# A change to a kernel

A Trainium2 kernel in Tile for eight cores. Each change is traced through the code before it is run; then its result is given, and at the end why.

## The inputs

From the reference program:

~~~python
D_MODEL = 1024
BATCH = 1
SEQ = 512
DEPTH = 1
N_MEM = 256
GRID_W = 64
HY_W = 512
NA_HEADS = 8
NA_HEAD_DIM = 64
NA_W = NA_HEADS * NA_HEAD_DIM
NA_WIN_ROWS = 8
NA_WIN_COLS = 16
SC_W = 512
XA_HEADS = 4
XA_HEAD_DIM = D_MODEL // XA_HEADS
D_FF = 2816
HY_ORDER = 2
HY_EMB = 33
HY_HIDDEN = 64
HY_FAST_DECAY = 0.3
HY_SLOW_DECAY = 1.5
HY_TARGET = 1e-2
N_BRANCH = 3
EPS = 1e-6
PROJ_W = 3 * HY_W + 3 * NA_W + 3 * SC_W + N_BRANCH * D_MODEL
kernel_name = "hybrid_hyena_natten_shortconv_encoder"
_drawn_inputs = setup_float32
def setup_float32(seed: int = 0) -> dict:
    key = jax.random.key(0)
    ks = jax.random.split(key, 24)
    def nrm(k, shape, scale):
        return jax.random.normal(k, shape, jnp.float32) * scale
    return {
        "x": nrm(ks[0], (BATCH, SEQ, D_MODEL), 1.0),
        "mem": nrm(ks[1], (BATCH, N_MEM, D_MODEL), 1.0),
        "norm_gains": 1.0 + nrm(ks[2], (DEPTH, 6, D_MODEL), 0.05),
        "mem_norm": 1.0 + nrm(ks[3], (DEPTH, D_MODEL), 0.05),
        "w_in": nrm(ks[4], (DEPTH, D_MODEL, PROJ_W), D_MODEL ** -0.5),
        "gate_bias": nrm(ks[5], (DEPTH, N_BRANCH, D_MODEL), 0.02),
        "hy_short_w": nrm(ks[6], (DEPTH, 3, 3 * HY_W), 3 ** -0.5),
        "hy_w1": nrm(ks[7], (DEPTH, HY_EMB, HY_HIDDEN), HY_EMB ** -0.5),
        "hy_b1": nrm(ks[8], (DEPTH, HY_HIDDEN), 0.02),
        "hy_w2": nrm(ks[9], (DEPTH, HY_HIDDEN, HY_HIDDEN), HY_HIDDEN ** -0.5),
        "hy_b2": nrm(ks[10], (DEPTH, HY_HIDDEN), 0.02),
        "hy_w3": nrm(ks[11], (DEPTH, HY_HIDDEN, 2 * HY_ORDER * HY_W), 0.05 * HY_HIDDEN ** -0.5),
        "hy_freq": 1.0 + nrm(ks[12], (DEPTH, 2, HY_HIDDEN), 0.05),
        "hy_bias": nrm(ks[13], (DEPTH, HY_ORDER, HY_W), 0.1),
        "na_rpb": nrm(ks[14], (DEPTH, NA_HEADS, 2 * NA_WIN_ROWS - 1, 2 * NA_WIN_COLS - 1), 0.02),
        "sc_conv_w": nrm(ks[15], (DEPTH, 3, SC_W), 3 ** -0.5),
        "w_branch": nrm(ks[16], (DEPTH, N_BRANCH, HY_W, D_MODEL), HY_W ** -0.5),
        "w_out": nrm(ks[17], (DEPTH, D_MODEL, D_MODEL), D_MODEL ** -0.5),
        "xa_wq": nrm(ks[18], (DEPTH, D_MODEL, D_MODEL), D_MODEL ** -0.5),
        "xa_wkv": nrm(ks[19], (DEPTH, D_MODEL, 2 * D_MODEL), D_MODEL ** -0.5),
        "xa_wo": nrm(ks[20], (DEPTH, D_MODEL, D_MODEL), D_MODEL ** -0.5),
        "ffn_up": nrm(ks[21], (DEPTH, D_MODEL, 2 * D_FF), D_MODEL ** -0.5),
        "ffn_conv": nrm(ks[22], (DEPTH, 3, 2 * D_FF), 3 ** -0.5),
        "ffn_down": nrm(ks[23], (DEPTH, D_FF, D_MODEL), D_FF ** -0.5),
    }
def setup_float32(seed=0):
    import zlib
    import numpy as np
    out = dict(_drawn_inputs(seed))
    spreads = {}
    factors = {'gate_bias': 8.0, 'hy_b1': 8.0, 'hy_b2': 8.0, 'hy_freq': 8.0, 'na_rpb': 26.761}
    for name, (base, spread) in spreads.items():
        noise = np.random.default_rng([zlib.crc32(name.encode()), seed]).standard_normal(out[name].shape)
        drawn = base * np.exp(spread * noise) if base else spread * noise
        out[name] = __import__('jax').numpy.asarray(drawn.astype(out[name].dtype))
    for name, factor in factors.items():
        out[name] = (out[name] * factor).astype(out[name].dtype)
    return out
def setup_inputs():
    return {k: jnp.asarray(v).astype(jnp.bfloat16) for k, v in setup_float32(0).items()}
~~~

## The kernel

This version passes the check below. Parts that the changes do not touch are left out, as marked.

~~~python
import math
import ml_dtypes
import numpy as np
import concourse.bass as bass
from concourse import mybir
BF = mybir.dt.bfloat16
F32 = mybir.dt.float32
ALU = mybir.AluOpType
ACT = mybir.ActivationFunctionType
AX = mybir.AxisListType
G = [list(range(8))]
EPS = 1e-6
MAGIC = 12582912.0
ALL = ("core_a", "core_b", "hbm")
PAIR = ("core_a", "core_b")
W0 = (0, 8, 24, 32)
def input_shard_spec():
    return {
        "gate_bias": (None, None, ALL),
        "hy_bias": (None, None, ALL),
        "na_rpb": (None, ALL, None, None),
        "sc_conv_w": (None, None, ALL),
        "xa_wq": (None, "hbm", PAIR),
        "xa_wo": (None, PAIR, "hbm"),
        "ffn_down": (None, ALL, None),
    }
def _consts():
    i = np.arange(512)
    ang = np.pi * np.outer(2 * i + 1, 2 * i + 1) / 2048.0
    dft = np.stack([np.cos(ang), np.sin(ang)]).reshape(2, 4, 128, 512).transpose(2, 0, 1, 3)
    dft = np.ascontiguousarray(dft.reshape(128, 4096)).astype(ml_dtypes.bfloat16)
    w = np.pi * (2 * i + 1) / 1024.0
    cw = (np.cos(w / 2) / 512).reshape(4, 128).T
    sw = (np.sin(w / 2) / 512).reshape(4, 128).T
    fcst = np.ascontiguousarray(np.concatenate([cw, sw, -cw], 1)).astype(np.float32)
    f32 = np.float32
    t = np.linspace(0.0, 1.0, 512, dtype=f32)[:, None]
    ww = (2.0 * math.pi * np.arange(512, dtype=f32)[:, None] / 512).astype(f32)
    f = np.linspace(1e-4, 15, 16, dtype=f32)[None, :]
    z = np.concatenate([t, np.cos(f * ww), -np.sin(f * ww)], -1).astype(f32)
    zh = z.astype(ml_dtypes.bfloat16)
    zl = (z - zh.astype(f32)).astype(ml_dtypes.bfloat16)
    z66 = np.ascontiguousarray(np.concatenate([zh.T, zl.T], 1))
    deltas = np.abs(np.linspace(math.log(1e-2) / 1.5, math.log(1e-2) / 0.3, 512, dtype=f32))
    dec = np.exp(-t * deltas[None, :]).astype(f32)
    dec = np.ascontiguousarray(dec.reshape(4, 128, 8, 64).transpose(2, 1, 0, 3).reshape(8, 128, 256))
    ident = np.eye(128, dtype=f32)
    masks = np.zeros((3, 8, 16, 8, 32), f32)
    for n, ti in enumerate((0, 1, 3)):
        c = 16 * ti + np.arange(16)
        cs = np.clip(c - 8, 0, 48)
        kc = W0[ti] + np.arange(32)
        ok = (kc[None] >= cs[:, None]) & (kc[None] < cs[:, None] + 16)
        masks[n] = np.where(ok, 0.0, -1e30)[None, :, None, :]
    masks = masks.reshape(3, 128, 256)[:, ::-1].transpose(1, 0, 2).reshape(128, 768)
    cpk = np.ascontiguousarray(np.concatenate([ident, masks, ident[::-1]], 1)).astype(ml_dtypes.bfloat16)
    return dft, fcst, z66, dec, cpk
def kernel(tc, ins, outs):
    nc = tc.nc
    V, S, T, P, SY = nc.vector, nc.scalar, nc.tensor, nc.gpsimd, nc.sync
    dft_d, fc_d, z_d, dec_d, cpk_d = _consts()
    dft_d = nc.inline_tensor(dft_d, name="c_dft")
    fc_d = nc.inline_tensor(fc_d, name="c_fc")
    z_d = nc.inline_tensor(z_d, name="c_z")
    dec_d = nc.inline_tensor(dec_d, name="c_dec")
    cpk_d = nc.inline_tensor(cpk_d, name="c_pk")
    scr2 = nc.dram_tensor("rpb_win", [3, 16, 480], BF)
    scr = nc.dram_tensor("rpb_pad", [15, 64], BF)
    pid = SY.partition_id()
    ds = bass.ds
    from contextlib import ExitStack
    with ExitStack() as es:
        main_pool = es.enter_context(tc.sbuf_pool(name="sb", bufs=1))
        wk2 = es.enter_context(tc.sbuf_pool(name="wk", bufs=2))
        es2 = ExitStack()
        pp = [
            es2.enter_context(tc.psum_pool(name="ps", bufs=4)),
            es2.enter_context(tc.psum_pool(name="tpp", bufs=4)),
        ]
        cur = [es2.enter_context(tc.sbuf_pool(name="early", bufs=1))]
        def sb(shape, dt=BF, name=None):
            return cur[0].tile(shape, dt, name=name)
        def msb(shape, dt=BF, name=None):
            return main_pool.tile(shape, dt, name=name)
        def mm():
            return pp[0].tile([128, 512], F32, name="mm")
        def tp():
            return pp[1].tile([128, 1024], BF, name="tp")
        x_sb = sb([128, 4, 1024], name="x_sb")
        xr = ins["x"][0].rearrange("(t p) n -> p t n", p=128)
        for t in range(4):
            S.dma_start(out=x_sb[:, t, :], in_=xr[:, t, :])
        dft = sb([128, 2, 4, 512], name="dft")
        dfr = dft_d[:, :].rearrange("p (a k f) -> p a k f", a=2, k=4)
        for a in range(2):
            S.dma_start(out=dft[:, a], in_=dfr[:, a])
        S.preload_act_table(ACT.Sqrt)
        w_in = ins["w_in"][0].rearrange("(k p) n -> p k n", p=128)
        def load_w(name, cols, width, off):
            w = sb([128, 8, len(cols) * width], name=name)
            for n, c in enumerate(cols):
                SY.dma_start(out=w[:, :, n * width : (n + 1) * width], in_=w_in[:, :, ds(off + c, width)])
            return w
        warmt = msb([128, 512], name="warmt")
        P.memset(warmt[:], 0)
        pad = sb([15, 64], name="pad")
# ... lines 107 to 111 left out
        SY.dma_start(out=ident_t[:], in_=cpk_d[:, 0:128])
        ident = ident_t[:]
        zt = sb([33, 2, 512], name="zt")
        SY.dma_start(out=zt[:], in_=z_d[:, :].rearrange("p (a t) -> p a t", a=2))
        w1s = sb([33, 64], name="w1s")
        SY.dma_start(out=w1s[:], in_=ins["hy_w1"][0])
        prf = sb([4, 2, 64], name="prf")
        for n, nm in ((0, "hy_b1"), (1, "hy_b2")):
            SY.dma_start(out=prf[n : n + 1], in_=ins[nm][:, :].unsqueeze(1).to_broadcast([1, 2, 64]))
        SY.dma_start(out=prf[2:4], in_=ins["hy_freq"][0].unsqueeze(1).to_broadcast([2, 2, 64]))
        prow = msb([54, 128], name="prow")
        V.memset(prow[:], 0)
        SY.dma_start(out=prow[0:48, :], in_=ins["norm_gains"][0].rearrange("a (k p) -> (a k) p", p=128))
        hs = ins["hy_short_w"][0].rearrange("a (g c) -> a g c", g=3)
        SY.dma_start(out=prow[48:51, :].rearrange("a (g c) -> a g c", g=2), in_=hs[:, 0:2, ds(o64, 64)])
        SY.dma_start(out=prow[51:54, 0:64], in_=hs[:, 2, ds(o64, 64)])
        wT0 = load_w("wT0", (0, 512), 64, o64)
        w2b = sb([128, 64], name="w2b")
        SY.dma_start(out=w2b[0:64, :], in_=ins["hy_w2"][0])
        SY.dma_start(out=w2b[64:128, :], in_=ins["hy_w2"][0])
        w3 = sb([128, 4, 64], name="w3")
        for hf in range(2):
            SY.dma_start(
# ... lines 135 to 137 left out
        SY.dma_start(out=dec[:], in_=dec_d[ds(pid, 1), :, :].rearrange("o p (t c) -> p (o t) c", t=4))
        wT1 = load_w("wT1", (1536, 2048), 64, o64)
        brow = sb([1, 128], name="brow")
        SY.dma_start(out=brow[:], in_=ins["hy_bias"][:, :, :].rearrange("o a c -> o (a c)"))
        fcst = sb([128, 12], F32, name="fcst")
        SY.dma_start(out=fcst[:], in_=fc_d[:, :])
        wnv = load_w("wnv", (2560,), 64, o64)
        mhalf = msb([128, 1], F32, name="mhalf")
        P.memset(mhalf[:], -0.5)
        epst = msb([128, 1], F32, name="epst")
        P.memset(epst[:], EPS)
        epst4 = msb([128, 1], F32, name="epst4")
        P.memset(epst4[:], 4 * EPS)
        nb = sb([128, 3, 256], name="nb")
        for n, ti in enumerate((0, 1, 3)):
            src = bass.AP(scr, W0[ti] - 16 * ti + 16, [[1, 16], [64, 15], [1, 32]])
            P.dma_start(out=scr2[n].rearrange("c (a b) -> c a b", a=15), in_=src)
        prow3 = msb([14, 128], name="prow3")
        P.memset(prow3[:], 0)
# ... lines 157 to 166 left out
        wT2 = load_w("wT2", (3584, 4096), 64, o64)
        mem = sb([128, 2, 1024], name="mem")
        SY.dma_start(out=mem[:], in_=ins["mem"][0].rearrange("(t p) n -> p t n", p=128))
        hd2 = nc.s_assert_within(pid >> 1, 0, 3) * 256
        wkv = ins["xa_wkv"][0].rearrange("(k p) n -> p k n", p=128)
        wk = sb([128, 8, 256], name="wk_sb")
        SY.dma_start(out=wk[:], in_=wkv[:, :, ds(hd2, 256)])
        wq = sb([128, 4, 256], name="wq_sb")
        SY.dma_start(out=wq[:], in_=ins["xa_wq"][0].rearrange("(k p) n -> p k n", p=128))
# ... lines 176 to 182 left out
        SY.dma_start(out=wv[:], in_=wkv[:, :, ds(hd2 + 1024, 256)])
        wo = sb([128, 2, 512], name="wo_sb")
        SY.dma_start(out=wo[:], in_=ins["xa_wo"][0].rearrange("(k p) n -> p k n", p=128))
# ... lines 186 to 200 left out
        for a in range(3):
            SY.dma_start(
                out=prow2[4 * a : 4 * a + 4, :],
                in_=fcv[a, :, ds(pid * 352, 256)].rearrange("g (j c) -> g j c", j=2),
            )
            SY.dma_start(out=prow2[12 + 2 * a : 14 + 2 * a, 0:96], in_=fcv[a, :, ds(pid * 352 + 256, 96)])
        wout = msb([128, 8, 1024], name="wout")
        SY.dma_start(out=wout[:], in_=ins["w_out"][0].rearrange("(a p) n -> p a n", p=128))
        mo = es.enter_context(tc.manual_schedule(engines={T.engine}))
        def warm(n):
            p_ = mm()
            for _ in range(n):
                T.matmul(p_[:], warmt[:, 0:128], warmt[:], start=True, stop=True)
        warm(8)
        def params(src, n):
            t_ = tp()
            T.transpose(t_[:, 0:n], src, ident[0:n, 0:n])
            g_ = msb([128, n], F32, name="gc%d" % n)
            V.tensor_copy(g_[:], t_[:, 0:n])
            return g_
        pf = params(prf[:].rearrange("p a c -> p (a c)"), 4)
        fq = sb([128, 2], F32, name="fq")
        V.tensor_scalar(fq[:], pf[:, 2:4], 1.0 / (2 * math.pi), None, op0=ALU.mult)
        bq = sb([128, 2], F32, name="bq")
        V.tensor_tensor(bq[:], pf[:, 0:2], fq[:], op=ALU.mult)
        def row_norm(src, nt, dst, tag, use_pool):
            ss = sb([128, nt], F32, name=tag + "ss")
            rs = sb([128, nt], F32, name=tag + "rs")
            for t in range(nt):
                c = slice(t, t + 1)
                junk = wk2.tile([128, 1024], BF, name="junk")
                if t % 2:
                    V.tensor_tensor_reduce(
                        junk[:], src[:, t, :], src[:, t, :], 1.0, 0.0, op0=ALU.mult, op1=ALU.add, accum_out=ss[:, c]
                    )
                else:
                    S.activation(junk[:], src[:, t, :], ACT.Square, accum_out=ss[:, c])
                if use_pool:
                    V.tensor_scalar(rs[:, c], ss[:, c], 1.0 / 1024, EPS, op0=ALU.mult, op1=ALU.add)
                    P.tensor_tensor(rs[:, c], rs[:, c], mhalf[:, 0:1], op=ALU.pow)
                else:
                    last = S.activation(rs[:, c], ss[:, c], ACT.Sqrt, scale=1.0 / 1024, bias=epst[:])
                    V.reciprocal(rs[:, c], rs[:, c])
                V.tensor_scalar(dst[:, t, :], src[:, t, :], rs[:, c], None, op0=ALU.mult)
            return None if use_pool else last
        def sin_layer(p_, col, dst):
            y = wk2.tile([128, 256], F32, name="fy")
            V.tensor_scalar(y[:], p_[:, 0:256], fq[:, col : col + 1], bq[:, col : col + 1], op0=ALU.mult, op1=ALU.add)
            n_ = wk2.tile([128, 256], F32, name="fn")
            V.tensor_scalar(n_[:], y[:], MAGIC, MAGIC, op0=ALU.add, op1=ALU.subtract)
            V.tensor_tensor(y[:], y[:], n_[:], op=ALU.subtract)
            return S.activation(dst[:], y[:], ACT.Sin, scale=6.283185)
        p2 = mm()
        for hf in range(2):
            for a in range(2):
                T.matmul(
                    p2[64 * hf : 64 * hf + 64, 0:256], w1s[:], zt[:, a, 256 * hf : 256 * hf + 256],
                    start=(a == 0), stop=(a == 1),
                )
        warm(12)
        xn = x_sb
        lastn = row_norm(x_sb, 4, xn, "x", False)
        with tc.issue_after(lastn.ins):
            S.preload_act_table(ACT.Sin)
        hT = sb([128, 8, 512], name="hT")
        h1 = sb([128, 256], F32, name="h1")
        sin_layer(p2, 0, h1)
        w2f = sb([128, 128], F32, name="w2f")
        V.memset(w2f[:], 0)
        for hf in range(2):
            q = slice(64 * hf, 64 * hf + 64)
            V.tensor_copy(w2f[q, q], w2b[q, :])
        gc = params(prow[:], 54)
        gc3 = params(prow3[:], 14)
        def gain(n):
            return gc[:, 8 * n : 8 * n + 8]
        gbh = msb([128, 3], F32, name="gbh")
        V.tensor_scalar(gbh[:], gc3[:, 8:11], 0.5, None, op0=ALU.mult)
        pairm = msb([128, 128], F32, name="pairm")
        for c in range(2):
            V.tensor_tensor(pairm[:, 64 * c : 64 * c + 64], ident[:, 0:64], ident[:, 64:128], op=ALU.add)
        hbank = [tp() for _ in range(4)]
        for t in range(4):
            for k in range(8):
                o = (k % 2) * 512 + t * 128
                T.transpose(hbank[k // 2][:, o : o + 128], xn[:, t, k * 128 : k * 128 + 128], ident)
        for k in range(8):
            src = hbank[k // 2][:, (k % 2) * 512 : (k % 2) * 512 + 512]
            if k // 2 % 2:
                S.activation(hT[:, k, :], src, ACT.Copy, scale=gc[:, k : k + 1])
            else:
                V.tensor_scalar(hT[:, k, :], src, gc[:, k : k + 1], None, op0=ALU.mult)
        p2 = mm()
        T.matmul(p2[:, 0:256], w2f[:], h1[:], start=True, stop=True)
        h2 = sb([128, 256], BF, name="h2")
        last_sin = sin_layer(p2, 1, h2)
        with tc.issue_after(last_sin.ins):
            S.preload_act_table(ACT.Exp)
        ysend = sb([128, 8, 3, 64], name="ysend")
        gsend = sb([128, 8, 3, 64], name="gsend")
        def ysl(p0, p1, b):
            return ysend[p0:p1, :, b, :]
        def proj(w, c0, c1):
            p_ = mm()
            for k in range(8):
                T.matmul(p_[0 : c1 - c0, :], w[:, k, c0:c1], hT[:, k, :], start=(k == 0), stop=(k == 7))
            return p_
        def conv3(dst, src, taps, m):
            S.activation(dst[0:m, :], src[0:m, :], ACT.Copy, scale=taps[1])
            V.scalar_tensor_tensor(dst[0:m, 1:512], src[0:m, 0:511], taps[0], dst[0:m, 1:512], op0=ALU.mult, op1=ALU.add)
            V.scalar_tensor_tensor(dst[0:m, 0:511], src[0:m, 1:512], taps[2], dst[0:m, 0:511], op0=ALU.mult, op1=ALU.add)
        diag = sb([128, 3, 128], name="diag")
        for a in range(3):
            V.tensor_scalar(diag[:, a, :], ident, gc[:, 48 + a : 49 + a], None, op0=ALU.mult)
        c0 = sb([128, 514], name="c0")
        V.memset(c0[:, 0:514:513], 0)
        pT0 = proj(wT0, 0, 128)
        S.activation(c0[:, 1:513], pT0[:], ACT.Copy)
        hd = sb([128, 4, 4, 64], F32, name="hd")
        for t2 in range(2):
            p_ = mm()
            q = slice(64 * t2, 64 * t2 + 64)
            for tt in range(2):
                T.matmul(
                    p_[:, tt * 256 : tt * 256 + 256], h2[q, tt * 128 : tt * 128 + 128],
                    w3[q].rearrange("p g c -> p (g c)"), start=True, stop=True,
                )
            for tt in range(2):
# ... lines 329 to 336 left out
        V.memset(hdv[0:1, 0, 1, :], 0)
        V.tensor_tensor(hdv[0:1, 0, 0, :], hdv[0:1, 0, 0, :], brow[:], op=ALU.add)
        pT1 = proj(wT1, 0, 128)
        qT = sb([64, 512], name="qT")
        kT = sb([64, 512], name="kT")
        S.activation(
            qT[:].rearrange("p (i r c) -> p i r c", i=4, r=8),
            pT1[0:64, :].rearrange("p (r i c) -> p i r c", r=8, i=4),
            ACT.Copy,
            scale=0.125,
        )
        S.activation(kT[:], pT1[64:128, :], ACT.Copy)
        pv0 = mm()
        for t in range(4):
            for a in range(3):
                T.matmul(
                    pv0[:, t * 128 : t * 128 + 128], c0[:, t * 128 + a : t * 128 + a + 128], diag[:, a, :],
                    start=(a == 0), stop=(a == 2),
                )
# ... lines 356 to 359 left out
        vw = sb([128, 8, 64], name="vw")
        pvw = mm()
        for k in range(8):
            for hf in range(2):
# ... lines 364 to 368 left out
        for i in range(4):
            (S.copy if i % 2 else V.tensor_copy)(
                vwT[:, i, :].rearrange("p (r c) -> p r c", r=4),
                pvw[:, 0:256].rearrange("p (r c) -> p r c", r=4)[:, :, W0[i] : W0[i] + 32],
            )
        hpm = sb([128, 4, 2, 128], name="hpm")
        V.tensor_tensor(hpm[:, :, 0, :], hdv[:, :, 0, :], hdv[:, :, 1, :], op=ALU.add)
        V.tensor_tensor(hpm[:, :, 1, :], hdv[:, :, 0, :], hdv[:, :, 1, :], op=ALU.subtract)
        kre = sb([128, 2, 4, 64], F32, name="kre")
        kim = sb([128, 2, 4, 64], F32, name="kim")
        for ft in range(4):
            p_ = mm()
            for cs in range(2):
                for k in range(4):
                    T.matmul(
                        p_[:, cs * 256 : cs * 256 + 256],
                        dft[:, cs, k, ft * 128 : ft * 128 + 128],
                        hpm[:, k].rearrange("p a c -> p (a c)"),
                        start=(k == 0),
# ... lines 388 to 390 left out
            ka = wk2.tile([128, 2, 2, 64], F32, name="ka")
            S.activation(ka[:, 0], pv[:, 0, 0], ACT.Copy, scale=fcst[:, ft : ft + 1])
            S.activation(ka[:, 1], pv[:, 1, 1], ACT.Copy, scale=fcst[:, 8 + ft : 9 + ft])
            V.scalar_tensor_tensor(kre[:, :, ft], pv[:, 1, 0], fcst[:, 4 + ft : 5 + ft], ka[:, 0], op0=ALU.mult, op1=ALU.add)
            V.scalar_tensor_tensor(kim[:, :, ft], pv[:, 0, 1], fcst[:, 4 + ft : 5 + ft], ka[:, 1], op0=ALU.mult, op1=ALU.add)
        def spectrum(rhs, o, yri):
            zz = [mm(), mm()]
            for cs in range(2):
                for ft in range(4):
                    for k in range(4):
                        T.matmul(
                            zz[cs][:, ft * 64 : ft * 64 + 64],
                            dft[:, cs, k, ft * 128 : ft * 128 + 128],
                            rhs(k),
                            start=(k == 0),
                            stop=(k == 3),
                        )
            kr = kre[:, o].rearrange("p f c -> p (f c)")
            ki = kim[:, o].rearrange("p f c -> p (f c)")
            za = wk2.tile([128, 2, 256], BF, name="za")
            zb = wk2.tile([128, 2, 256], BF, name="zb")
            V.tensor_tensor(za[:, 0], zz[0][:, 0:256], kr, op=ALU.mult)
            V.tensor_tensor(zb[:, 1], zz[0][:, 0:256], ki, op=ALU.mult)
            V.tensor_tensor(zb[:, 0], zz[1][:, 0:256], ki, op=ALU.mult)
            V.tensor_tensor(yri[:, 0], za[:, 0], zb[:, 0], op=ALU.add)
            V.tensor_tensor(za[:, 1], zz[1][:, 0:256], kr, op=ALU.mult)
            V.tensor_tensor(yri[:, 1], za[:, 1], zb[:, 1], op=ALU.subtract)
        yri = sb([128, 2, 256], name="yri")
        spectrum(lambda k: vx[:, k, 0:64], 0, yri)
        nbm = sb([128, 3, 256], name="nbm")
        P.tensor_tensor(nbm[:], nb[:], cpk[:, 0:768].rearrange("p (a b) -> p a b", a=3), op=ALU.add)
        k3 = kT[:].rearrange("p (r c) -> p r c", r=8)
        pr = sb([128, 4, 256], name="pr")
# ... lines 424 to 426 left out
        for i2 in range(2):
            p_ = mm()
            for ii in range(2):
                i = 2 * i2 + ii
                o = p_[:, ii * 256 : ii * 256 + 256]
                T.matmul(o, cpk[:, 768:896], nbm[:, (0, 1, 1, 2)[i], :], start=True, stop=False)
                T.matmul(
                    o, qT[:, 128 * i : 128 * i + 128], k3[:, :, W0[i] : W0[i] + 32], start=False, stop=True
                )
            V.tensor_reduce(
                nmx[:, 2 * i2 : 2 * i2 + 2], p_[:].rearrange("p (a b) -> p a b", a=2), axis=AX.X, op=ALU.max, negate=True
            )
            for ii in range(2):
                i = 2 * i2 + ii
                S.activation(
                    pr[:, i, :], p_[:, ii * 256 : ii * 256 + 256], ACT.Exp, bias=nmx[:, i : i + 1],
                    accum_out=psm[:, i : i + 1],
                )
        V.reciprocal(prc[:], psm[:])
        pT3 = proj(wT3, 0, 128)
        x2c = sb([64, 512], name="x2c")
        conv3(x2c, pT3, [gc[0:64, 51 + a : 52 + a] for a in range(3)], 64)
        bg = sb([64, 512], name="bg")
        S.activation(bg[:], pT3[64:128, :], ACT.Copy)
        zp = mm()
        for t in range(4):
            n_ = 0
            for cs in range(2):
                for ft in range(4):
                    T.matmul(
                        zp[:, t * 64 : t * 64 + 64],
                        dft[:, cs, ft, t * 128 : t * 128 + 128],
                        yri[:, cs, ft * 64 : ft * 64 + 64],
                        start=(n_ == 0),
                        stop=(n_ == 7),
                    )
                    n_ += 1
        z2 = sb([128, 4, 64], name="z2")
        V.tensor_tensor(z2[:], zp[:, 0:256].rearrange("p (t c) -> p t c", t=4), vx[:, :, 64:128], op=ALU.mult)
        pT2 = proj(wT2, 0, 128)
        xs = sb([64, 512], name="xs")
        S.activation(xs[:], pT2[64:128, :], ACT.Copy)
        cx = sb([64, 512], name="cx")
        V.tensor_tensor(cx[:], pT2[0:64, :], xs[:], op=ALU.mult)
        cc_ = sb([64, 512], name="cc_")
        conv3(cc_, cx, [gc3[0:64, 11 + a : 12 + a] for a in range(3)], 64)
        V.tensor_tensor(
            ysl(0, 64, 2), cc_[:].rearrange("p (s r) -> p s r", s=8), bg[:].rearrange("p (s r) -> p s r", s=8), op=ALU.mult
        )
        V.tensor_copy(ysl(64, 128, 2), ysl(0, 64, 2))
        yri2 = sb([128, 2, 256], name="yri2")
        spectrum(lambda k: z2[:, k, :], 1, yri2)
        t_ = tp()
        for i in range(4):
            T.transpose(t_[:, i * 128 : i * 128 + 128], vwT[:, i, :], ident)
        S.activation(vw[:], t_[:, 0:512].rearrange("p (a c) -> p a c", a=8), ACT.Copy)
        pt = sb([128, 8, 128], name="pt")
        t_ = tp()
        for i in range(4):
            V.tensor_scalar(pr[:, i, :], pr[:, i, :], prc[:, i : i + 1], None, op0=ALU.mult)
            for hf in range(2):
                T.transpose(t_[:, (2 * i + hf) * 128 : (2 * i + hf + 1) * 128], pr[:, i, hf * 128 : hf * 128 + 128], ident)
        S.activation(pt[:, 0:4], t_[:, 0:512].rearrange("p (a c) -> p a c", a=4), ACT.Copy)
        V.tensor_copy(pt[:, 4:8], t_[:, 512:1024].rearrange("p (a c) -> p a c", a=4))
        po = mm()
        for i in range(4):
            for hf in range(2):
                T.matmul(
                    po[0:64, i * 128 : i * 128 + 128], vw[:, 2 * i + hf, :], pt[:, 2 * i + hf, :],
                    start=(hf == 0), stop=(hf == 1),
                )
        for i in range(4):
            S.activation(
                ysend[0:64, :, 1, 16 * i : 16 * i + 16],
                po[0:64, i * 128 : i * 128 + 128].rearrange("p (r c) -> p r c", r=8),
                ACT.Copy,
            )
        V.tensor_copy(ysl(64, 128, 1), ysl(0, 64, 1))
        memn = mem
        row_norm(mem, 2, memn, "m", True)
        memT = sb([128, 8, 256], name="memT")
        for k4 in range(2):
            t_ = tp()
            for kk in range(4):
                for t in range(2):
                    k = 4 * k4 + kk
                    T.transpose(t_[:, kk * 256 + t * 128 : kk * 256 + t * 128 + 128], memn[:, t, k * 128 : k * 128 + 128], ident)
            for kk in range(4):
                k = 4 * k4 + kk
                V.tensor_scalar(memT[:, k, :], t_[:, kk * 256 : kk * 256 + 256], gc3[:, k : k + 1], None, op0=ALU.mult)
        py = mm()
        n_ = 0
        for cs in range(2):
            for ft in range(4):
                for hf in range(2):
                    T.matmul(
                        py[64 * hf : 64 * hf + 64, 0:256], yri2[:, cs, ft * 64 : ft * 64 + 64],
                        dft[:, cs, ft, 256 * hf : 256 * hf + 256], start=(n_ == 0), stop=(n_ == 7),
                    )
                n_ += 1
        for hf in range(2):
            V.tensor_tensor(
                ysend[0:64, 4 * hf : 4 * hf + 4, 0, :],
                py[64 * hf : 64 * hf + 64, 0:256].rearrange("p (s r) -> p s r", s=4),
                x2c[:, 256 * hf : 256 * hf + 256].rearrange("p (s r) -> p s r", s=4), op=ALU.mult,
            )
        V.tensor_copy(ysl(64, 128, 0), ysl(0, 64, 0))
        def exchange2(dsts, srcs, **kw):
            with tc.collective(replica_groups=G, shared_outs=dsts, sems=2) as cc:
                incs = [cc.remote_dma_broadcast_einops(d, x, remote_sem=r, **kw) for d, x, r in zip(dsts, srcs, cc.sems)]
                for d, r, inc in zip(dsts, cc.sems, incs):
                    cc.wait_inc(r, inc, acquire=[d])
        def exchange(dst, src, stream=None, **kw):
            with tc.collective(replica_groups=G, shared_outs=[dst], sems=1, stream=stream) as cc:
                (r,) = cc.sems
                inc = cc.remote_dma_broadcast_einops(dst, src, remote_sem=r, **kw)
                cc.wait_inc(r, inc, acquire=[dst])
        yrecv = msb([128, 8, 3, 64], name="yrecv")
# ... lines 545 to 548 left out
        kmT = sb([128, 2, 256], name="kmT")
        p_ = mm()
        for dt_ in range(2):
            for k in range(8):
                T.matmul(
                    p_[:, dt_ * 256 : dt_ * 256 + 256], wk[:, k, dt_ * 128 : dt_ * 128 + 128], memT[:, k, :],
                    start=(k == 0), stop=(k == 7),
                )
        S.activation(kmT[:], p_[:].rearrange("p (a c) -> p a c", a=2), ACT.Copy)
        wqT = sb([128, 2, 512], name="wqT")
        t_ = tp()
        for it in range(4):
            for dt_ in range(2):
                T.transpose(
                    t_[:, dt_ * 512 + it * 128 : dt_ * 512 + it * 128 + 128], wq[:, it, dt_ * 128 : dt_ * 128 + 128], ident
                )
        V.tensor_copy(wqT[:], t_[:].rearrange("p (a c) -> p a c", a=2))
        asend = sb([128, 4, 256], name="asend")
        g2h = sb([128, 4], F32, name="g2h")
        t_ = tp()
        T.transpose(t_[:, 0:4], g2r[:], ident[0:4, 0:4])
        V.tensor_scalar(g2h[:], t_[:, 0:4], 1.0 / 16, None, op0=ALU.mult)
        for i2 in range(2):
            p_ = mm()
            for ii in range(2):
                it = 2 * i2 + ii
# ... lines 575 to 579 left out
            for ii in range(2):
                it = 2 * i2 + ii
                V.tensor_scalar(asend[:, it, :], p_[:, ii * 256 : ii * 256 + 256], g2h[:, it : it + 1], None, op0=ALU.mult)
        vmT = sb([128, 2, 256], name="vmT")
        p_ = mm()
        for dt_ in range(2):
            for k in range(8):
                T.matmul(
                    p_[:, dt_ * 256 : dt_ * 256 + 256], wv[:, k, dt_ * 128 : dt_ * 128 + 128], memT[:, k, :],
                    start=(k == 0), stop=(k == 7),
                )
        S.activation(vmT[:], p_[:].rearrange("p (a c) -> p a c", a=2), ACT.Copy)
        usend = msb([128, 2, 512], name="usend")
        for mt in range(2):
            p_ = mm()
            for dt_ in range(2):
                T.matmul(p_[:], vmT[:, dt_, mt * 128 : mt * 128 + 128], wo[:, dt_, :], start=(dt_ == 0), stop=(dt_ == 1))
            S.activation(usend[:, mt, :], p_[:], ACT.Copy)
        for b in range(3):
            pg = proj(wG, 128 * b, 128 * b + 128)
            lasta = S.activation(
                gsend[:, :, b, :], pg[:].rearrange("p (s r) -> p s r", s=8), ACT.Tanh, bias=gbh[:, b : b + 1], scale=0.5
            )
        grecv = msb([128, 8, 3, 64], name="grecv")
        exchange(
            grecv[:].rearrange("p s b r -> p s (b r)"), gsend[:].rearrange("p s b r -> p s (b r)"),
            rearrange="R p S f -> S p R f",
        )
        a_all = msb([128, 8, 1024], name="a_all")
        exchange(a_all[:], asend[:].rearrange("p a b -> p (a b)"), repeat="R p f -> S p R f")
        with tc.issue_after(lasta.ins):
            S.preload_act_table(ACT.Sqrt)
        es2.close()
        pp[0] = es.enter_context(tc.psum_pool(name="ps2", bufs=7, reuse_waits="tile"))
        pp[1] = es.enter_context(tc.psum_pool(name="tpp2", bufs=1, reuse_waits="tile"))
        cur[0] = es.enter_context(tc.sbuf_pool(name="late", bufs=1, reuse_waits="tile"))
        wk3 = es.enter_context(tc.sbuf_pool(name="wk3", bufs=2, reuse_waits="tile"))
        u_all = sb([128, 8, 1024], name="u_all")
        exchange(u_all[:], usend[:].rearrange("p a b -> p (a b)"), repeat="R p f -> S p R f")
# ... lines 619 to 623 left out
        for b in range(3):
            p_ = mm()
            for j in range(8):
                for a in range(4):
# ... lines 628 to 632 left out
            V.scalar_tensor_tensor(
                u_[:], grecv[:, :, b, :], 1.0, p_[:].rearrange("p (k r) -> p k r", k=8), op0=ALU.add, op1=ALU.mult
            )
            us.append(u_)
        mg = sb([128, 8, 64], name="mg")
        V.tensor_tensor(mg[:], us[0][:], us[1][:], op=ALU.add)
        V.tensor_tensor(mg[:], mg[:], us[2][:], op=ALU.add)
        def halves_mm(terms):
            p_ = mm()
            n = len(terms)
            for i, (lhs, rhs) in enumerate(terms):
                for c in range(2):
                    T.matmul(p_[64 * c : 64 * c + 64, :], lhs, rhs(c), start=(i == 0), stop=(i == n - 1))
            return p_
        def rstd(ss, bias, name):
            p_ = mm()
            n = len(ss)
            for i, a in enumerate(ss):
                T.matmul(p_[:, 0:1], pairm[:], a, start=(i == 0), stop=(i == n - 1))
            rs = sb([128, 1], F32, name=name)
            rstd.last = S.activation(rs[:], p_[:, 0:1], ACT.Sqrt, scale=1.0 / 1024, bias=bias[:])
            V.reciprocal(rs[:], rs[:])
            return rs
        def sumsq(src, name):
            ss = sb([128, 1], F32, name=name)
            junk = wk3.tile([128, 512], BF, name="junk3")
            S.activation(junk[:], src, ACT.Square, accum_out=ss[:])
            return ss[:]
        def norm_residual(p_, bias, g, res, name):
            ss = sumsq(p_[:], name + "ss")
            og = sb([128, 512], F32, name=name + "og")
            V.tensor_tensor(og[:], p_[:], g, op=ALU.mult)
            rs = rstd([ss], bias, name + "rs")
            ob = sb([128, 512], name=name + "b")
            V.scalar_tensor_tensor(ob[:], og[:], rs[:], res, op0=ALU.mult, op1=ALU.add)
            of = sb([128, 512], F32, name=name + "f")
            V.scalar_tensor_tensor(of[:], og[:], rs[:], res, op0=ALU.mult, op1=ALU.add)
            return ob, of
# ... lines 671 to 685 left out
        t_ = tp()
# ... lines 687 to 713 left out
        t_ = tp()
# ... lines 715 to 762 left out
        JM = ((0, 128), (1, 128), (2, 96))
        ups = [(j, m, g, mm()) for j, m in JM for g in range(2)]
        def up_part(t, q):
            j, m, g, p_ = t
            for jj in range(2):
                for c in range(2):
                    T.matmul(
                        p_[0:m, :], wup[:, c * 4 + 2 * q + jj, g, 128 * j : 128 * j + m], halls[q][:, :, jj, c, :],
                        start=(q == 0 and jj == 0 and c == 0), stop=(q == 1 and jj == 1 and c == 1),
                    )
        for t in ups[:2]:
            up_part(t, 0)
        for i, t in enumerate(ups):
# ... lines 776 to 779 left out
            cv = wk3.tile([128, 512], BF, name="cv%d" % g)
            cols = [(4 * a + 2 * g + j) if j < 2 else (12 + 2 * a + g) for a in range(3)]
            conv3(cv, p_, [gf[0:m, c : c + 1] for c in cols], m)
            if g == 0:
                ge = wk3.tile([128, 512], BF, name="ge")
# ... lines 785 to 815 left out
        for hh in range(2):
# ... lines 817 to 820 left out
            junk = wk3.tile([128, 512], BF, name="junk3")
# ... lines 822 to 845 left out
~~~

## The check

Each version is built for the chip and then run in the instruction-level simulator with its race detector on. The run must end, and the outputs must be finite and agree with the reference within bounds. A version can fail by a data race, a semaphore race, a deadlock, NaN or inf, wrong values, a read of memory that it has not written, or a refusal by the build. The simulator fills memory that was never written with NaN and refuses most reads of bytes that still belong to an earlier tile. Tile gives a tile its slot at its first write; tiles of one tag take their slots in the order in which the code first writes them, while other ready work may be reordered; a deadlock over slots is found when the kernel is built.

## Change 1, to the kernel above

~~~diff
--- before.py
+++ after.py
@@ -90,11 +90,6 @@
         xr = ins["x"][0].rearrange("(t p) n -> p t n", p=128)
         for t in range(4):
             S.dma_start(out=x_sb[:, t, :], in_=xr[:, t, :])
-        dft = sb([128, 2, 4, 512], name="dft")
-        dfr = dft_d[:, :].rearrange("p (a k f) -> p a k f", a=2, k=4)
-        for a in range(2):
-            S.dma_start(out=dft[:, a], in_=dfr[:, a])
-        S.preload_act_table(ACT.Sqrt)
         w_in = ins["w_in"][0].rearrange("(k p) n -> p k n", p=128)
         def load_w(name, cols, width, off):
             w = sb([128, 8, len(cols) * width], name=name)
@@ -122,6 +117,10 @@
         prow = msb([54, 128], name="prow")
         V.memset(prow[:], 0)
         SY.dma_start(out=prow[0:48, :], in_=ins["norm_gains"][0].rearrange("a (k p) -> (a k) p", p=128))
+        dft = sb([128, 2, 4, 512], name="dft")
+        dfr = dft_d[:, :].rearrange("p (a k f) -> p a k f", a=2, k=4)
+        for a in range(2):
+            SY.dma_start(out=dft[:, a], in_=dfr[:, a])
         hs = ins["hy_short_w"][0].rearrange("a (g c) -> a g c", g=3)
         SY.dma_start(out=prow[48:51, :].rearrange("a (g c) -> a g c", g=2), in_=hs[:, 0:2, ds(o64, 64)])
         SY.dma_start(out=prow[51:54, 0:64], in_=hs[:, 2, ds(o64, 64)])
@@ -207,22 +206,20 @@
         wout = msb([128, 8, 1024], name="wout")
         SY.dma_start(out=wout[:], in_=ins["w_out"][0].rearrange("(a p) n -> p a n", p=128))
         mo = es.enter_context(tc.manual_schedule(engines={T.engine}))
+        em = ExitStack()
+        em.enter_context(tc.manual_schedule(engines={V.engine, S.engine}))
+        S.preload_act_table(ACT.Sqrt)
         def warm(n):
             p_ = mm()
             for _ in range(n):
                 T.matmul(p_[:], warmt[:, 0:128], warmt[:], start=True, stop=True)
-        warm(8)
+        warm(7)
         def params(src, n):
             t_ = tp()
             T.transpose(t_[:, 0:n], src, ident[0:n, 0:n])
             g_ = msb([128, n], F32, name="gc%d" % n)
             V.tensor_copy(g_[:], t_[:, 0:n])
             return g_
-        pf = params(prf[:].rearrange("p a c -> p (a c)"), 4)
-        fq = sb([128, 2], F32, name="fq")
-        V.tensor_scalar(fq[:], pf[:, 2:4], 1.0 / (2 * math.pi), None, op0=ALU.mult)
-        bq = sb([128, 2], F32, name="bq")
-        V.tensor_tensor(bq[:], pf[:, 0:2], fq[:], op=ALU.mult)
         def row_norm(src, nt, dst, tag, use_pool):
             ss = sb([128, nt], F32, name=tag + "ss")
             rs = sb([128, nt], F32, name=tag + "rs")
@@ -257,12 +254,54 @@
                     p2[64 * hf : 64 * hf + 64, 0:256], w1s[:], zt[:, a, 256 * hf : 256 * hf + 256],
                     start=(a == 0), stop=(a == 1),
                 )
-        warm(12)
+        warm(4)
+        pf = params(prf[:].rearrange("p a c -> p (a c)"), 4)
+        fq = sb([128, 2], F32, name="fq")
+        V.tensor_scalar(fq[:], pf[:, 2:4], 1.0 / (2 * math.pi), None, op0=ALU.mult)
+        bq = sb([128, 2], F32, name="bq")
+        V.tensor_tensor(bq[:], pf[:, 0:2], fq[:], op=ALU.mult)
         xn = x_sb
-        lastn = row_norm(x_sb, 4, xn, "x", False)
-        with tc.issue_after(lastn.ins):
-            S.preload_act_table(ACT.Sin)
         hT = sb([128, 8, 512], name="hT")
+        xss = sb([128, 4], F32, name="xss")
+        xrs = sb([128, 4], F32, name="xrs")
+        def x_sq(t):
+            c = slice(t, t + 1)
+            junk = wk2.tile([128, 1024], BF, name="junk")
+            if t % 2:
+                V.tensor_tensor_reduce(
+                    junk[:], x_sb[:, t, :], x_sb[:, t, :], 1.0, 0.0, op0=ALU.mult, op1=ALU.add, accum_out=xss[:, c]
+                )
+            else:
+                S.activation(junk[:], x_sb[:, t, :], ACT.Square, accum_out=xss[:, c])
+        def x_sqrt(t):
+            c = slice(t, t + 1)
+            S.activation(xrs[:, c], xss[:, c], ACT.Sqrt, scale=1.0 / 1024, bias=epst[:])
+        def x_scale(t):
+            c = slice(t, t + 1)
+            V.reciprocal(xrs[:, c], xrs[:, c])
+            V.tensor_scalar(xn[:, t, :], x_sb[:, t, :], xrs[:, c], None, op0=ALU.mult)
+        hbank = [tp() for _ in range(4)]
+        def x_tr(t):
+            for k in range(8):
+                o = (k % 2) * 512 + t * 128
+                T.transpose(hbank[k // 2][:, o : o + 128], xn[:, t, k * 128 : k * 128 + 128], ident)
+        x_sq(0)
+        x_sqrt(0)
+        x_sq(1)
+        x_sq(2)
+        x_scale(0)
+        x_tr(0)
+        x_sq(3)
+        x_sqrt(1)
+        x_sqrt(2)
+        x_sqrt(3)
+        S.preload_act_table(ACT.Sin)
+        x_scale(1)
+        x_tr(1)
+        x_scale(2)
+        x_tr(2)
+        x_scale(3)
+        x_tr(3)
         h1 = sb([128, 256], F32, name="h1")
         sin_layer(p2, 0, h1)
         w2f = sb([128, 128], F32, name="w2f")
@@ -279,23 +318,19 @@
         pairm = msb([128, 128], F32, name="pairm")
         for c in range(2):
             V.tensor_tensor(pairm[:, 64 * c : 64 * c + 64], ident[:, 0:64], ident[:, 64:128], op=ALU.add)
-        hbank = [tp() for _ in range(4)]
-        for t in range(4):
-            for k in range(8):
-                o = (k % 2) * 512 + t * 128
-                T.transpose(hbank[k // 2][:, o : o + 128], xn[:, t, k * 128 : k * 128 + 128], ident)
         for k in range(8):
             src = hbank[k // 2][:, (k % 2) * 512 : (k % 2) * 512 + 512]
             if k // 2 % 2:
                 S.activation(hT[:, k, :], src, ACT.Copy, scale=gc[:, k : k + 1])
             else:
                 V.tensor_scalar(hT[:, k, :], src, gc[:, k : k + 1], None, op0=ALU.mult)
+        diag = sb([128, 3, 128], name="diag")
+        for a in range(3):
+            V.tensor_scalar(diag[:, a, :], ident, gc[:, 48 + a : 49 + a], None, op0=ALU.mult)
         p2 = mm()
         T.matmul(p2[:, 0:256], w2f[:], h1[:], start=True, stop=True)
         h2 = sb([128, 256], BF, name="h2")
         last_sin = sin_layer(p2, 1, h2)
-        with tc.issue_after(last_sin.ins):
-            S.preload_act_table(ACT.Exp)
         ysend = sb([128, 8, 3, 64], name="ysend")
         gsend = sb([128, 8, 3, 64], name="gsend")
         def ysl(p0, p1, b):
@@ -309,13 +344,11 @@
             S.activation(dst[0:m, :], src[0:m, :], ACT.Copy, scale=taps[1])
             V.scalar_tensor_tensor(dst[0:m, 1:512], src[0:m, 0:511], taps[0], dst[0:m, 1:512], op0=ALU.mult, op1=ALU.add)
             V.scalar_tensor_tensor(dst[0:m, 0:511], src[0:m, 1:512], taps[2], dst[0:m, 0:511], op0=ALU.mult, op1=ALU.add)
-        diag = sb([128, 3, 128], name="diag")
-        for a in range(3):
-            V.tensor_scalar(diag[:, a, :], ident, gc[:, 48 + a : 49 + a], None, op0=ALU.mult)
         c0 = sb([128, 514], name="c0")
         V.memset(c0[:, 0:514:513], 0)
         pT0 = proj(wT0, 0, 128)
         S.activation(c0[:, 1:513], pT0[:], ACT.Copy)
+        S.preload_act_table(ACT.Exp)
         hd = sb([128, 4, 4, 64], F32, name="hd")
         for t2 in range(2):
             p_ = mm()
@@ -443,11 +476,9 @@
                     accum_out=psm[:, i : i + 1],
                 )
         V.reciprocal(prc[:], psm[:])
+        memn = mem
+        row_norm(mem, 2, memn, "m", True)
         pT3 = proj(wT3, 0, 128)
-        x2c = sb([64, 512], name="x2c")
-        conv3(x2c, pT3, [gc[0:64, 51 + a : 52 + a] for a in range(3)], 64)
-        bg = sb([64, 512], name="bg")
-        S.activation(bg[:], pT3[64:128, :], ACT.Copy)
         zp = mm()
         for t in range(4):
             n_ = 0
@@ -464,22 +495,16 @@
         z2 = sb([128, 4, 64], name="z2")
         V.tensor_tensor(z2[:], zp[:, 0:256].rearrange("p (t c) -> p t c", t=4), vx[:, :, 64:128], op=ALU.mult)
         pT2 = proj(wT2, 0, 128)
-        xs = sb([64, 512], name="xs")
-        S.activation(xs[:], pT2[64:128, :], ACT.Copy)
-        cx = sb([64, 512], name="cx")
-        V.tensor_tensor(cx[:], pT2[0:64, :], xs[:], op=ALU.mult)
-        cc_ = sb([64, 512], name="cc_")
-        conv3(cc_, cx, [gc3[0:64, 11 + a : 12 + a] for a in range(3)], 64)
-        V.tensor_tensor(
-            ysl(0, 64, 2), cc_[:].rearrange("p (s r) -> p s r", s=8), bg[:].rearrange("p (s r) -> p s r", s=8), op=ALU.mult
-        )
-        V.tensor_copy(ysl(64, 128, 2), ysl(0, 64, 2))
         yri2 = sb([128, 2, 256], name="yri2")
         spectrum(lambda k: z2[:, k, :], 1, yri2)
         t_ = tp()
         for i in range(4):
             T.transpose(t_[:, i * 128 : i * 128 + 128], vwT[:, i, :], ident)
         S.activation(vw[:], t_[:, 0:512].rearrange("p (a c) -> p a c", a=8), ACT.Copy)
+        x2c = sb([64, 512], name="x2c")
+        conv3(x2c, pT3, [gc[0:64, 51 + a : 52 + a] for a in range(3)], 64)
+        bg = sb([64, 512], name="bg")
+        S.activation(bg[:], pT3[64:128, :], ACT.Copy)
         pt = sb([128, 8, 128], name="pt")
         t_ = tp()
         for i in range(4):
@@ -502,18 +527,16 @@
                 ACT.Copy,
             )
         V.tensor_copy(ysl(64, 128, 1), ysl(0, 64, 1))
-        memn = mem
-        row_norm(mem, 2, memn, "m", True)
-        memT = sb([128, 8, 256], name="memT")
-        for k4 in range(2):
-            t_ = tp()
-            for kk in range(4):
-                for t in range(2):
-                    k = 4 * k4 + kk
-                    T.transpose(t_[:, kk * 256 + t * 128 : kk * 256 + t * 128 + 128], memn[:, t, k * 128 : k * 128 + 128], ident)
-            for kk in range(4):
-                k = 4 * k4 + kk
-                V.tensor_scalar(memT[:, k, :], t_[:, kk * 256 : kk * 256 + 256], gc3[:, k : k + 1], None, op0=ALU.mult)
+        xs = sb([64, 512], name="xs")
+        S.activation(xs[:], pT2[64:128, :], ACT.Copy)
+        cx = sb([64, 512], name="cx")
+        V.tensor_tensor(cx[:], pT2[0:64, :], xs[:], op=ALU.mult)
+        cc_ = sb([64, 512], name="cc_")
+        conv3(cc_, cx, [gc3[0:64, 11 + a : 12 + a] for a in range(3)], 64)
+        V.tensor_tensor(
+            ysl(0, 64, 2), cc_[:].rearrange("p (s r) -> p s r", s=8), bg[:].rearrange("p (s r) -> p s r", s=8), op=ALU.mult
+        )
+        V.tensor_copy(ysl(64, 128, 2), ysl(0, 64, 2))
         py = mm()
         n_ = 0
         for cs in range(2):
@@ -531,6 +554,19 @@
                 x2c[:, 256 * hf : 256 * hf + 256].rearrange("p (s r) -> p s r", s=4), op=ALU.mult,
             )
         V.tensor_copy(ysl(64, 128, 0), ysl(0, 64, 0))
+        memT = sb([128, 8, 256], name="memT")
+        for k4 in range(2):
+            t_ = tp()
+            for kk in range(4):
+                for t in range(2):
+                    k = 4 * k4 + kk
+                    T.transpose(t_[:, kk * 256 + t * 128 : kk * 256 + t * 128 + 128], memn[:, t, k * 128 : k * 128 + 128], ident)
+            for kk in range(4):
+                k = 4 * k4 + kk
+                if k4:
+                    S.activation(memT[:, k, :], t_[:, kk * 256 : kk * 256 + 256], ACT.Copy, scale=gc3[:, k : k + 1])
+                else:
+                    V.tensor_scalar(memT[:, k, :], t_[:, kk * 256 : kk * 256 + 256], gc3[:, k : k + 1], None, op0=ALU.mult)
         def exchange2(dsts, srcs, **kw):
             with tc.collective(replica_groups=G, shared_outs=dsts, sems=2) as cc:
                 incs = [cc.remote_dma_broadcast_einops(d, x, remote_sem=r, **kw) for d, x, r in zip(dsts, srcs, cc.sems)]
@@ -600,6 +636,7 @@
             lasta = S.activation(
                 gsend[:, :, b, :], pg[:].rearrange("p (s r) -> p s r", s=8), ACT.Tanh, bias=gbh[:, b : b + 1], scale=0.5
             )
+        em.close()
         grecv = msb([128, 8, 3, 64], name="grecv")
         exchange(
             grecv[:].rearrange("p s b r -> p s (b r)"), gsend[:].rearrange("p s b r -> p s (b r)"),
~~~

### Trace

1. Hunks in order.
 - a) `dft` tile and its two loads leave the S queue; the early `preload_act_table(ACT.Sqrt)` leaves.
 - b) `dft` reappears after the `prow[0:48]` load, loaded by SY.
 - c) `em` opens `manual_schedule` for V and S; Sqrt preload goes inside it; `warm(8)` becomes `warm(7)`; `params(prf)`, `fq`, `bq` leave.
 - d) `warm(12)` becomes `warm(4)`; `params(prf)`, `fq`, `bq` return here; the x row norm is unrolled into `x_sq`, `x_sqrt`, `x_scale`, `x_tr` with new tiles `xss`, `xrs`; `hbank = [tp() for _ in range(4)]` and all its transposes now sit here, before `sin_layer(p2, 0, h1)`.
 - e) the old `hbank` block leaves its place after `pairm`; `diag` moves up behind the `hT` copies; the Exp preload leaves `issue_after`.
 - f) Exp preload lands after the `c0` copy.
 - g) mem row norm moves before `pT3`; `x2c`, `bg`, then `xs`, `cx`, `cc_` move later; `memT` moves behind `ysl(64, 128, 0)`, its second half on S.
 - h) `em.close()` after the gate Tanh.
 Tags touched: `mm` (pool `ps`, 4 slots), `tp` (pool `tpp`, 4 slots), `junk` (2 slots).

2. `dft`. Writers: `SY.dma_start(out=dft[:, a], in_=dfr[:, a])`, a = 0, 1, both covering [128, 4, 512]. First reader is the `hpm` matmul loop, far later. `dft_d` is defined at the top. Name, shape and dtype are unchanged; SY may issue plain DMAs. Closed.

3. New operands. `xss` and `xrs` are [128, 4] F32 in SBUF, written column by column through `accum_out=xss[:, c]` and `S.activation(xrs[:, c], xss[:, c], ACT.Sqrt, ...)`. `epst` is memset by P earlier. Order for t = 0: `x_sq(0)`, `x_sqrt(0)`, `x_scale(0)`. For t = 3: `x_sq(3)`, `x_sqrt(3)`, `x_scale(3)`. Each column is written before it is read. `memT` on S reads PSUM bf16 and writes SBUF with a pointer scale, which the PSUM access table allows. Growth is 32 bytes per partition, so no space sum is needed.

4. `junk` has 2 slots: four tiles in `x_sq`, t = 0 (S), 1 (V), 2 (S), 3 (V). The third needs a free slot, and the first's writer is an S instruction earlier in S order; the fourth needs one too, and the second's writer is earlier in V order. No circle.

5. `mm` slots early on. `warm(7)` takes one, with no reader; `p2` takes a second; `warm(4)` a third. The `warm` tiles are released after T's own writes. `p2` is read by `sin_layer`, whose V order is after `x_scale(3)`. The next `mm` tile is the second `p2`, so four suffice. Closed.

6. `tp` slots. A tile of [128, 1024] BF is 2048 bytes per partition, one bank; with `bufs=4` in each pool, the eight banks are all taken, so the `tp` tag has exactly four slots. T is under `manual_schedule`, so its instructions follow code order.
 - First tile: `params(prf)`: `T.transpose(t_[:, 0:n], ...)`, read by `V.tensor_copy(g_[:], t_[:, 0:n])`, then released. V order places that copy before `x_sq(1)`. It waits on T and `prf`.
 - Next: `x_tr(0)` writes `hbank[k // 2]`. k = 0, 1 give hbank[0]; k = 2, 3 hbank[1]; k = 4, 5 hbank[2]; k = 6, 7 hbank[3]. The first trip therefore claims four tiles. The fourth slot may be the one of the prf tile, released as above. After `x_tr(0)` all four slots belong to `hbank`.
 - `x_tr(1)`, `x_tr(2)`, `x_tr(3)` write further columns, o up to 512 + 384; no new tiles.

7. Who frees an `hbank` tile? Its only readers are the `hT` lines:
 `S.activation(hT[:, k, :], src, ACT.Copy, scale=gc[:, k : k + 1])` for k = 2, 3, 6, 7 and `V.tensor_scalar(hT[:, k, :], src, gc[:, k : k + 1], ...)` for k = 0, 1, 4, 5. Each of the eight reads `gc`. Hence no `hbank` slot is released before `gc` exists.

8. Who writes `gc`? The unchanged line `gc = params(prow[:], 54)`, after the `w2f` copies. Is it still behind the moved `x_tr` calls? Hunk d ends at `h1 = sb(...)`, `sin_layer(p2, 0, h1)`, `w2f = ...`; the unchanged lines that follow are `V.memset(w2f[:], 0)`, the `w2f` copies, then `gc = params(prow[:], 54)` and `gc3 = params(prow3[:], 14)`. So yes. Inside: `t_ = tp()`, then `T.transpose(t_[:, 0:n], src, ident[0:n, 0:n])`. This is the sixth `tp` tile overall, and a fifth one live next to the four `hbank` tiles.

9. Following the circle. The transpose into this `t_` needs a `tp` slot; all four are held by `hbank[0..3]`. The earliest release, `hbank[0]`, needs the k = 0 and k = 1 copies. Those need `gc[:, 0:1]`, `gc[:, 1:2]`, which come from `V.tensor_copy(g_[:], t_[:, 0:n])`, which needs the transpose into `t_`. The circle closes.
 Could the order of first writes be swapped so that `gc` gets its slot first? T keeps program order, and tiles of one tag are first written in code order; all four `hbank` tiles are first written in `x_tr(0)`. No schedule escapes.
 Before the change, `gc` and `gc3` were produced ahead of the `hbank` transposes, so both `params` tiles were free before the four slots were claimed. The move removed precisely that.

10. Could `gc` be obtained otherwise? `gc%d` is only the SBUF tile's name, and no other printed line assigns `gc`. The same cycle also blocks `gc3`, whose tile follows.

11. Remaining places, briefly. V and S in code order: `pT3` and `pT2` now stay live in `mm` across `spectrum`. At `spectrum(..., 1, yri2)` the live tiles are `pT3`, `pT2` and `zz` two: four slots; `zp` was read by `z2`, ahead on V. The next `mm` tile is `po`, which can take a `zz` slot, whose V readers come ahead of it in V order. The count is tight yet closes. The mem norm's Square, `tensor_tensor_reduce` and P power are legal as in `row_norm`; `memn` is scaled before the later `memT` transposes.

12. Weighing. Reads, operands and the new statistics tiles hold up. One certain fault was found: a slot cycle over tag `tp` between the `hbank` tiles and the `prow` transpose that supplies `gc`. It involves no timing and should be met when the kernel is built, before any value exists. The forecast is a deadlock over PSUM slots at build time.

Verdict before the run: it deadlocks (chance of passing: 2 in 100).

### Result

The version deadlocked.

~~~text
concourse.bass_interp.DeadlockException: Deadlock detected!
Tile tp_331 (needed by I-332, InstMatmult from kernel.py::219) is waiting for a slot of tag 'tp' (without tag= or offset=, a tile's tag is its name) of pool 'tpp' (bufs=4); all of that tag's slots are held by tp_263, tp_264, tp_265, tp_266.
If the tiles on a line above must be live at the same time, raise bufs= for their tag or give some of them another tag.
Core 0, ins I-334, InstTensorCopy from kernel.py::221 deadlocked waiting for instruction I-332, InstMatmult from kernel.py::219 to complete in instruction I-334
Core 0, ins I-336, InstMatmult from kernel.py::219 deadlocked waiting for instruction I-332, InstMatmult from kernel.py::219 to start in instruction I-336
Core 0, ins I-338, InstTensorCopy from kernel.py::221 deadlocked waiting for instruction I-336, InstMatmult from kernel.py::219 to complete in instruction I-338
Core 0, ins I-338, InstTensorCopy from kernel.py::221 deadlocked waiting for instruction I-334, InstTensorCopy from kernel.py::221 to start in instruction I-338
Core 0, ins I-340, InstTensorScalarPtr from kernel.py::317 deadlocked waiting for instruction I-338, InstTensorCopy from kernel.py::221 to complete in instruction I-340
Core 0, ins I-342, InstTensorTensor from kernel.py::320 deadlocked waiting for instruction I-340, InstTensorScalarPtr from kernel.py::317 to start in instruction I-342
Core 0, ins I-343, InstTensorTensor from kernel.py::320 deadlocked waiting for instruction I-342, InstTensorTensor from kernel.py::320 to start in instruction I-343
Core 0, ins I-344, InstTensorScalarPtr from kernel.py::326 deadlocked waiting for instruction I-334, InstTensorCopy from kernel.py::221 to complete in instruction I-344
Core 0, ins I-344, InstTensorScalarPtr from kernel.py::326 deadlocked waiting for i
~~~

## Trying a fix

Step 9 found this fault. tp_331 is the `prow` transpose tile, I-332 its write, I-334 the `gc` copy, and tp_263 to tp_266 are `hbank`; I-344 is the k = 0 `hT` copy. I-336 and I-338 are `gc3`, the slip of step 10. The message is cut.

~~~diff
--- before.py
+++ after.py
@@ -291,4 +291,6 @@
         x_sq(2)
         x_scale(0)
+        gc = params(prow[:], 54)
+        gc3 = params(prow3[:], 14)
         x_tr(0)
         x_sq(3)
@@ -310,6 +312,4 @@
             q = slice(64 * hf, 64 * hf + 64)
             V.tensor_copy(w2f[q, q], w2b[q, :])
-        gc = params(prow[:], 54)
-        gc3 = params(prow3[:], 14)
         def gain(n):
             return gc[:, 8 * n : 8 * n + 8]
~~~

Both `params` tiles are now written and copied out before `x_tr(0)` claims four `tp` slots, and both copies precede the `hT` copies on V. `prow` and `prow3` are loaded earlier in the code, and no tile is added. The remaining risk is a hidden cycle in the reordered middle part, where `pT3`, `pT2` and two `zz` tiles fill `mm` exactly, or in left-out lines. The counts close there, so a pass is likely. Chance of passing: 87 in 100.

The patched version passed the check.

The patched version passed the check and was not run on a chip. The patch cures the fault for the check: both `params` tiles are free before the banks fill the tag. In the patched order `x_tr(0)` on T and `x_sq(3)` on V follow the `prow` and `prow3` work. That `prow3` is "loaded earlier in the code" rests on left-out lines, so it is only likely. No other printed place needs mending.

## Why change 1 failed

The rule comes from Tile's slot handling and the message: a further tile of a full tag waits until all accesses to one of the tiles that hold its slots are done, so for at least one of them those accesses must not need what the waiting tile supplies. Here the copies out of every `hbank` tile need `gc`.

In the kernel before the change, the `params` lines came before the first writes of `hbank`. The copies on V that free the `params` tiles read no `hbank` tile, so those slots were free again when the banks took all four.

On a chip. The build stops while the instructions are being ordered, so no program exists and nothing reaches a chip.

The trace in hindsight. The forecast was right, by the true cause. Steps 6 to 9 decided it. Step 10's claim that `gc3` is blocked too is confirmed by the message's line in which I-336 waits for I-332. The try calls this a slip of step 10, and that is wrong.

Step 3 is false in "Growth is 32 bytes per partition", and step 1 in "with new tiles `xss`, `xrs`": the removed `row_norm(x_sb, 4, xn, "x", False)` already made `tag + "ss"` and `tag + "rs"`, the same [128, 4] F32 tiles under the same names, so these add 0 bytes.

Step 11's `mm` count of four live tiles around the second `spectrum` recounts correctly, and the patched version, which keeps that order, bears it out.

To carry over. When a change moves the first writes of a group of tiles that fills a tag's slots, list what the accesses that free each slot need, and check that at least one slot can be freed without anything that the next waiting tile of that tag supplies.
